# Hidden-tile transposes split into two halves run by a queue across later products, with a second staging plane and a reordered down projection

A Trainium2 kernel in Tile, reviewed for correctness before it was run.

## The reference

~~~python
import math
import jax, jax.numpy as jnp
from jax import lax
import numpy as np
D_MODEL = 2048
BATCH = 1
SEQ = 256
DEPTH = 1
D_MIX = D_MODEL
D_LRU = D_MIX // 2
D_SC = D_MIX - D_LRU
N_LRU_HEADS = 8
LRU_HEAD_DIM = D_LRU // N_LRU_HEADS
N_SC_HEADS = 8
LRU_CONV_WIDTH = 4
SC_CONV_WIDTH = 3
LRU_C = 8.0
D_FF = 5632
FFN_RESIDUAL_SCALE = 0.5
NORM_EPS = 1e-6
D_IN_PROJ = 2 * D_LRU + 3 * D_SC
kernel_name = "hawk_shortconv_macaron_hybrid"
def rms_norm(x, gain):
    xf = x.astype(jnp.float32)
    var = jnp.mean(xf * xf, axis=-1, keepdims=True)
    return (xf * lax.rsqrt(var + NORM_EPS) * gain.astype(jnp.float32)).astype(x.dtype)
def swiglu_ffn(x, w_gate, w_up, w_down):
    return (jax.nn.silu(x @ w_gate) * (x @ w_up)) @ w_down
def causal_depthwise_conv(x, w):
    K = w.shape[0]
    S = x.shape[1]
    xp = jnp.pad(x, ((0, 0), (K - 1, 0), (0, 0)))
    y = xp[:, 0:S] * w[0]
    for k in range(1, K):
        y = y + xp[:, k:k + S] * w[k]
    return y
def _lru_combine(left, right):
    a_l, b_l = left
    a_r, b_r = right
    return a_l * a_r, a_r * b_l + b_r
def rg_lru(x, w_a, b_a, w_i, b_i, lam):
    Bsz, S, W = x.shape
    xh = x.reshape(Bsz, S, N_LRU_HEADS, LRU_HEAD_DIM)
    r = jax.nn.sigmoid(jnp.einsum('bshi,hij->bshj', xh, w_a) + b_a).reshape(Bsz, S, W)
    i = jax.nn.sigmoid(jnp.einsum('bshi,hij->bshj', xh, w_i) + b_i).reshape(Bsz, S, W)
    log_a = -LRU_C * r.astype(jnp.float32) * jax.nn.softplus(-lam.astype(jnp.float32))
    a = jnp.exp(log_a)
    mult = jnp.sqrt(-jnp.expm1(2.0 * log_a))
    u = mult * (i * x).astype(jnp.float32)
    _, h = lax.associative_scan(_lru_combine, (a, u), axis=1)
    return h.astype(x.dtype)
def setup_inputs(seed: int = 0) -> dict:
    key = jax.random.key(seed)
    ks = jax.random.split(key, 32)
    f32 = jnp.float32
    def normal(k, shape, fan_in):
        return jax.random.normal(k, shape, f32) * (fan_in ** -0.5)
    def gain(k, shape):
        return 1.0 + 0.02 * jax.random.normal(k, shape, f32)
    def small(k, shape):
        return 0.01 * jax.random.normal(k, shape, f32)
    L = DEPTH
    a0 = jax.random.uniform(ks[13], (L, D_LRU), f32, 0.9, 0.999) ** (1.0 / LRU_C)
    lru_lambda = jnp.log(a0) - jnp.log1p(-a0)
    return {
        "x": jax.random.normal(ks[0], (BATCH, SEQ, D_MODEL), f32),
        "ffn1_norm": gain(ks[1], (L, D_MODEL)),
        "ffn1_w_gate": normal(ks[2], (L, D_MODEL, D_FF), D_MODEL),
        "ffn1_w_up": normal(ks[3], (L, D_MODEL, D_FF), D_MODEL),
        "ffn1_w_down": normal(ks[4], (L, D_FF, D_MODEL), D_FF),
        "mix_norm": gain(ks[5], (L, D_MODEL)),
        "w_in": normal(ks[6], (L, D_MODEL, D_IN_PROJ), D_MODEL),
        "lru_conv_w": normal(ks[7], (L, LRU_CONV_WIDTH, D_LRU), LRU_CONV_WIDTH),
        "lru_conv_b": small(ks[8], (L, D_LRU)),
        "lru_w_a": normal(ks[9], (L, N_LRU_HEADS, LRU_HEAD_DIM, LRU_HEAD_DIM), LRU_HEAD_DIM),
        "lru_b_a": small(ks[10], (L, N_LRU_HEADS, LRU_HEAD_DIM)),
        "lru_w_i": normal(ks[11], (L, N_LRU_HEADS, LRU_HEAD_DIM, LRU_HEAD_DIM), LRU_HEAD_DIM),
        "lru_b_i": small(ks[12], (L, N_LRU_HEADS, LRU_HEAD_DIM)),
        "lru_lambda": lru_lambda,
        "sc_conv_w": normal(ks[14], (L, SC_CONV_WIDTH, D_SC), SC_CONV_WIDTH),
        "lru_out_norm": gain(ks[15], (L, D_LRU)),
        "sc_out_norm": gain(ks[16], (L, D_SC)),
        "w_out": normal(ks[17], (L, D_MIX, D_MODEL), D_MIX),
        "ffn2_norm": gain(ks[18], (L, D_MODEL)),
        "ffn2_w_gate": normal(ks[19], (L, D_MODEL, D_FF), D_MODEL),
        "ffn2_w_up": normal(ks[20], (L, D_MODEL, D_FF), D_MODEL),
        "ffn2_w_down": normal(ks[21], (L, D_FF, D_MODEL), D_FF),
        "final_norm": gain(ks[22], (D_MODEL,)),
    }
def reference(x, ffn1_norm, ffn1_w_gate, ffn1_w_up, ffn1_w_down, mix_norm, w_in,
              lru_conv_w, lru_conv_b, lru_w_a, lru_b_a, lru_w_i, lru_b_i, lru_lambda,
              sc_conv_w, lru_out_norm, sc_out_norm, w_out,
              ffn2_norm, ffn2_w_gate, ffn2_w_up, ffn2_w_down, final_norm):
    for l in range(DEPTH):
        x = x + FFN_RESIDUAL_SCALE * swiglu_ffn(rms_norm(x, ffn1_norm[l]),
                                                ffn1_w_gate[l], ffn1_w_up[l], ffn1_w_down[l])
        z = rms_norm(x, mix_norm[l]) @ w_in[l]
        o = 0
        lru_x = z[..., o:o + D_LRU]; o += D_LRU
        lru_gate = z[..., o:o + D_LRU]; o += D_LRU
        sc_b = z[..., o:o + D_SC]; o += D_SC
        sc_c = z[..., o:o + D_SC]; o += D_SC
        sc_x = z[..., o:o + D_SC]
        xc = causal_depthwise_conv(lru_x, lru_conv_w[l]) + lru_conv_b[l]
        h = rg_lru(xc, lru_w_a[l], lru_b_a[l], lru_w_i[l], lru_b_i[l], lru_lambda[l])
        y_lru = h * jax.nn.gelu(lru_gate, approximate=True)
        y_sc = sc_b * causal_depthwise_conv(sc_c * sc_x, sc_conv_w[l])
        y = jnp.concatenate([rms_norm(y_lru, lru_out_norm[l]),
                             rms_norm(y_sc, sc_out_norm[l])], axis=-1)
        x = x + y @ w_out[l]
        x = x + FFN_RESIDUAL_SCALE * swiglu_ffn(rms_norm(x, ffn2_norm[l]),
                                                ffn2_w_gate[l], ffn2_w_up[l], ffn2_w_down[l])
    return rms_norm(x, final_norm)
_drawn_inputs = setup_inputs
def setup_inputs(seed=0):
    import zlib
    import numpy as np
    out = dict(_drawn_inputs(seed))
    spreads = {}
    factors = {'ffn1_norm': 4.861,
     'lru_b_a': 49.762,
     'lru_b_i': 30.866,
     'lru_out_norm': 109.378,
     'sc_out_norm': 110.947,
     'ffn2_norm': 27.404,
     'final_norm': 22.639}
    for name, (base, spread) in spreads.items():
        noise = np.random.default_rng([zlib.crc32(name.encode()), seed]).standard_normal(out[name].shape)
        drawn = base * np.exp(spread * noise) if base else spread * noise
        out[name] = __import__('jax').numpy.asarray(drawn.astype(out[name].dtype))
    for name, factor in factors.items():
        out[name] = (out[name] * factor).astype(out[name].dtype)
    return out
~~~

## The kernel before

This version passed the check below.

Parts that the change does not touch are left out, as marked.

~~~python
import math
from collections import deque
from contextlib import ExitStack
import concourse.bass as bass
import concourse.tile as tile
from concourse import mybir
from concourse._compat import with_exitstack
from concourse.masks import make_identity
F32 = mybir.dt.float32
F32R = mybir.dt.float32r
U16 = mybir.dt.uint16
AF = mybir.ActivationFunctionType
ALU = mybir.AluOpType
AX = mybir.AxisListType
P = 128
D = 2048
S = 256
FF = 5632
NT = S // P
KD = D // P
KF = FF // P
CW = 512
NC_D = D // CW
UK = 4
NH = 8
EPS = 1e-6
SQRT_FLOOR = 2.0**-114
class Engine:
# ... lines 29 to 31 left out
    def __getattr__(self, name):
        def call(*args, **kwargs):
            ins = getattr(self.engine, name)(*args, **kwargs)
            return self.tc.keep_in_program_order(ins) if Engine.pinned else ins
        return call
@with_exitstack
def hybrid_block(ctx: ExitStack, tc: tile.TileContext, a: dict, out: bass.AP):
# ... lines 39 to 42 left out
    out = out[0]
    pending = deque()
    owed = [0.0]
    def defer(cost, fn):
        pending.append((cost, fn))
    def flush():
        while pending:
            pending.popleft()[1]()
    def pump(budget):
        owed[0] = min(owed[0], 0.0) + budget
        while pending and owed[0] > 0:
            cost, fn = pending.popleft()
            fn()
            owed[0] -= cost
    const = ctx.enter_context(tc.tile_pool(name="const", bufs=1))
    splits = ctx.enter_context(tc.tile_pool(name="splits", bufs=2))
    bigs = ctx.enter_context(tc.tile_pool(name="bigs", bufs=10))
    stream = ctx.enter_context(tc.tile_pool(name="stream", bufs=1, side="right"))
    raws = ctx.enter_context(tc.tile_pool(name="raws", bufs=3, side="right"))
    work = ctx.enter_context(tc.tile_pool(name="work", bufs=2, side="right"))
    psum = ctx.enter_context(tc.tile_pool(name="psum", bufs=8, space=bass.MemoryType.PSUM))
    def bank(name):
        return psum.tile([P, 512], F32, tag="ps", name=name)
    def f32(ap):
        return ap.bitcast(F32)
    xres = stream.tile([P, NT, D], F32, name="xres")
    def load_x(c):
        cs = slice(c * CW, (c + 1) * CW)
        nc.sync.dma_start(xres[:, :, cs], x[:, cs].rearrange("(t p) d -> p t d", p=P))
    ident = const.tile([P, P], F32, name="ident")
    make_identity(nc, ident)
    ones = const.tile([P, P], F32, name="ones")
    dve.memset(ones, 1.0)
    vec = {}
    def load_vectors(group, name, engine):
        n = sum(g[2] for g in group)
        rows = const.tile([n, P], F32, name=f"rows_{name}")
        cols = const.tile([P, n], F32, name=f"cols_{name}")
# ... lines 81 to 89 left out
        return turn
    first_turn = load_vectors([("ffn1_norm", a["ffn1_norm"][0], 16)], "first", nc.sync)
    load_x(0)
    root = const.tile([P, 1], F32, name="root")
# ... lines 94 to 119 left out
    def big(name):
        return bigs.tile([P, UK, 2 * S], F32R, tag="big", name=name)
    extra = []
    turn_of = {"raw": 0, "split": 0, "hold": False}
    def load(src, name, pieces=((0, UK),), loaded=None, kept=False):
        if kept is None and extra and not turn_of["hold"]:
            turn_of["raw"] += 1
            kept = turn_of["raw"] % 5 > 2
        if kept:
            raw = extra[1].tile([P, UK, CW], F32, tag="kept", name=f"raw_{name}", bufs=2)
        else:
            raw = raws.tile([P, UK, CW], F32, tag="raw", name=f"raw_{name}")
        for i, e in pieces:
            nc.sync.dma_start(raw[:, i:e, :], src[i * P : e * P].rearrange("(j p) c -> p j c", p=P))
            if loaded:
                loaded(i)
        return raw
    def parts_of(raw, name, pieces=((0, 2), (2, UK)), split=None):
        pool, bufs = splits, 2
        if extra:
            turn_of["split"] += 1
            if turn_of["split"] % 3 == 0:
                pool, bufs = extra[0], 1
        hi = pool.tile([P, UK, CW], F32R, tag="hi", name=f"hi_{name}", bufs=bufs)
        lo = pool.tile([P, UK, CW], F32R, tag="lo", name=f"lo_{name}", bufs=bufs)
        for i, e in pieces:
            if split:
                split(i)
            act.copy(hi[:, i:e, :], raw[:, i:e, :])
            if split:
                dve.tensor_tensor(lo[:, i:e, :], raw[:, i:e, :], f32(hi[:, i:e, :]), op=ALU.subtract)
        if not split:
            dve.tensor_tensor(lo, raw, f32(hi), op=ALU.subtract)
        return [(hi[:, j, :], lo[:, j, :]) for j in range(UK)]
    def unit(src, name):
        return parts_of(load(src, name, kept=None), name)
    def stationary(tile, t):
        return [(tile[:, j, t * P : (t + 1) * P], tile[:, j, S + t * P : S + (t + 1) * P]) for j in range(UK)]
    def multiply(targets, blk, apart=False, middle=None):
        more = dict(skip_group_check=True) if apart else {}
        for ps, st, begin, _ in targets:
            for j in range(UK):
                pe.matmul(ps, st[j][0], blk[j][0], start=begin and j == 0, stop=False, **more)
                pe.matmul(ps, st[j][1], blk[j][0], start=False, stop=False, **more)
        if middle:
            middle()
        for ps, st, _, end in targets:
            for j in range(UK):
                pe.matmul(ps, st[j][0], blk[j][1], start=False, stop=end and j == UK - 1, **more)
    class Norm:
        def __init__(self, name, gain):
            self.name, self.gain = name, gain
            self.xT = [None] * (KD // UK)
            self.ss = work.tile([P, NT, NC_D], F32, tag="ss", name=f"ss_{name}")
        def squares(self, c, engines=(act, act), spare=None):
            for t, engine in enumerate(engines):
                x, part = xres[:, t, c * CW : (c + 1) * CW], self.ss[:, t, c : c + 1]
                if engine is dve:
                    dve.scalar_tensor_tensor(spare(), x, 1.0, x, op0=ALU.mult, op1=ALU.mult, accum_out=part)
                else:
                    junk = work.tile([P, CW], F32, tag="junk", name=f"junk_{self.name}_{c}_{t}", bufs=1)
                    act.activation(junk, x, AF.Square, accum_out=part)
        def turn(self, ks):
            for k in ks:
                pt = bank(f"pt_{self.name}_{k}")[:, :S]
                for t in range(NT):
                    pe.transpose(pt[:, t * P : (t + 1) * P], xres[:, t, k * P : (k + 1) * P], ident)
                g = self.gain[:, k : k + 1]
                if k % UK == 0:
                    self.xT[k // UK] = big(f"xT_{self.name}_{k // UK}")
                xT = self.xT[k // UK][:, k % UK, :]
                hi, lo = xT[:, :S], xT[:, S:]
                act.activation(hi, pt, AF.Copy, scale=g)
                dve.scalar_tensor_tensor(lo, pt, g, f32(hi), op0=ALU.mult, op1=ALU.subtract)
        def later(self, c):
            defer(1.6, lambda: self.turn(range(4 * c, 4 * c + 4)))
            defer(0.1, lambda: self.squares(c))
        def factor(self):
            tot = work.tile([P, NT], F32, tag="tot", name=f"tot_{self.name}")
            dve.reduce_sum(tot, self.ss, axis=AX.X)
            self.r = inv_sqrt(tot, D, self.name)
        def rows(self):
            pb = bank(f"pb_{self.name}")
            for t in range(NT):
                dg = work.tile([P, P], F32, tag="diag", name=f"diag_{self.name}_{t}")
                dve.tensor_scalar(dg, ident, self.r[:, t : t + 1], None, op0=ALU.mult)
                pe.matmul(pb[:, t * P : (t + 1) * P], ones, dg, start=True, stop=True)
            self.bc = work.tile([P, S], F32, tag="bc", name=f"bc_{self.name}")
            dve.tensor_copy(self.bc, pb[:, :S])
    def inv_sqrt(tot, n, name, w=NT):
        def t(tag):
            return work.tile([P, w], F32, tag=f"{tag}{w}", name=f"{tag}_{name}")
        v, s, y, q, r = (t(tag) for tag in "vsyqr")
        dve.tensor_scalar(v, tot, 1.0 / n, EPS, op0=ALU.mult, op1=ALU.add)
        act.activation(s, v, AF.Sqrt)
        dve.reciprocal(y, s)
        dve.scalar_tensor_tensor(q, y, -0.5, y, op0=ALU.mult, op1=ALU.mult)
        dve.tensor_tensor(q, q, v, op=ALU.mult)
        dve.scalar_tensor_tensor(r, q, 1.5, y, op0=ALU.add, op1=ALU.mult)
        return r
    def columns(w, c0, xT, name):
        ps = [bank(f"ps_{name}_{f}") for f in range(4)]
        for u in range(KD // UK):
            blk = unit(w[u * UK * P : (u + 1) * UK * P, c0 : c0 + CW], f"{name}_{u}")
            for part in range(2):
                for j in range(UK):
                    x = xT[u][:, j, :]
                    for f in range(4):
                        wf = blk[j][part][:, f * P : (f + 1) * P]
                        if part == 0:
                            pe.matmul(ps[f], wf, x, start=u == 0 and j == 0, stop=False)
                        else:
                            end = u == KD // UK - 1 and j == UK - 1
                            pe.matmul(ps[f][:, :S], wf, x[:, :S], start=False, stop=end)
            pump(1.5)
        return ps
    def product(w, c, us, y, name):
        ps = [bank(f"ps_{name}_{t}") for t in range(NT)]
        cs = slice(c * CW, (c + 1) * CW)
        for i, u in enumerate(us):
            blk = unit(w[u * UK * P : (u + 1) * UK * P, cs], f"{name}_{u}")
            multiply([(ps[t], stationary(y(u), t), i == 0, i == len(us) - 1) for t in range(NT)], blk)
            pump(1.5)
        return ps
    def seven_of(sf, x0, x1, v, spare, parts, steps=None):
        a11, a12, a21, a22 = v[0, 0], v[0, 1], v[1, 0], v[1, 1]
        parts = iter(parts)
        def split(i, q):
            hi, lo = next(parts)
            act.copy(hi, q)
            dve.tensor_tensor(lo, q, f32(hi), op=ALU.subtract)
            sf[i] = [(hi[:, j, :], lo[:, j, :]) for j in range(UK)]
        sf.update({0: stationary(x0, 0), 1: stationary(x1, 0), 3: stationary(x1, 1)})
        dve.tensor_tensor(spare, a21, a22, op=ALU.add)
        split(4, spare)
        def adds():
            dve.tensor_tensor(a21, a11, a21, op=ALU.subtract)
            dve.tensor_tensor(a11, spare, a11, op=ALU.subtract)
        def rest():
            if steps is None:
                adds()
            split(5, a11)
            split(6, a21)
            dve.tensor_tensor(a12, a12, a11, op=ALU.subtract)
            split(2, a12)
        if steps is not None:
            steps.extend((adds, rest))
        return rest
    def quad(tile):
        return tile.rearrange("p (j c) -> p j c", j=UK)
    def seven(w, rows, cols, sf, xs, name, keep, done, between=None, ready=None):
        a, c, e, d = (bank(f"ps_{name}_{n}") for n in "aced")
        def get(u, n, kept=False):
            src = w[u * UK * P : (u + 1) * UK * P, cols[n] : cols[n] + CW]
            return load(src, f"{name}_{u}{n}", kept=kept)
        (r0, r1), two = rows, len(xs) > 1
        w11, first = ready or (get(r0, 0, True), None)
        w12 = get(r0, 1, True)
        b2, w22 = get(xs[0][0], 1), get(r1, 1)
        b3 = get(xs[1][0], 1) if two else None
        a2, w21 = get(xs[0][0], 0), get(r1, 0)
        a3 = get(xs[1][0], 0) if two else None
        def snap(ps, n):
            s = keep(f"{n}_{name}")
            act.copy(s, ps)
            return s
        def product_of(i, raw, ps, begin=False, end=True, blk=None):
            multiply([(ps, sf[i], begin, end)], blk or parts_of(raw, f"{name}_p{i}"), True)
        def usual(i, raw, n, *targets):
            blk = parts_of(raw, f"{name}_x{i}{n}")
            multiply([(ps, stationary(xs[i][1], t), b, z) for ps, t, b, z in targets], blk, True)
        product_of(0, w11, a, True, blk=first)
        s1 = snap(a, "s1")
        dve.tensor_tensor(w11, w12, w11, op=ALU.subtract)
        product_of(4, w11, c, True)
        s5 = snap(c, "s5")
        if between:
            between(0)
        usual(0, b2, 1, (e, 1, True, not two), (c, 0, False, False))
        if between:
            between(1)
        dve.tensor_tensor(w11, w22, w11, op=ALU.subtract)
        product_of(5, w11, a)
        u2 = snap(a, "u2")
        if between:
            between(2)
        if two:
            usual(1, b3, 1, (e, 1, False, True), (c, 0, False, False))
        dve.tensor_tensor(w12, w22, w12, op=ALU.subtract)
        product_of(6, w12, a)
        u3 = snap(a, "u3")
        done(1, 1, e, [u3, s5])
        product_of(2, w22, c)
        done(0, 1, c, [u2])
        usual(0, a2, 0, (d, 0, True, False), (a, 1, False, False))
        dve.tensor_tensor(w11, w21, w11, op=ALU.subtract)
        product_of(3, w11, a, end=not two)
        if two:
            usual(1, a3, 0, (a, 1, False, True), (d, 0, False, False))
        done(1, 0, a, [])
        product_of(1, w21, d)
        done(0, 0, d, [s1])
    def ffn(tag, norm, after, opening=False):
        with (
            tc.tile_pool(name=f"ffn{tag}", bufs=1) as fp,
            tc.tile_pool(name=f"more{tag}", bufs=1, side="right") as mp,
        ):
            extra.extend((fp, mp))
            turn_of["hold"] = True
            wg, wu, wd = (a[f"ffn{tag}_w_{s}"][0] for s in ("gate", "up", "down"))
            def keep(name, dt=F32):
                return fp.tile([P, CW], dt, tag="keep", name=name, bufs=13)
            def plane():
                return fp.tile([P, CW], F32, tag="plane", name=f"plane{tag}", bufs=1)
            hidden = {}
            turned = {}
            def turn_hidden(u, t, h, again):
                if u not in hidden:
                    hidden[u] = big(f"h{tag}_{u}")
                pt = plane()
                mixed = "p (f b) -> p b f"
                flat = "p (b f) -> p b f"
                act.copy(pt.bitcast(U16).rearrange(flat, b=2), h.bitcast(U16).rearrange(mixed, b=2))
                nc.sync.dma_start(
                    h.bitcast(U16).rearrange("p (r c) -> p r c", c=P), pt.bitcast(U16), transpose=True
                )
                act.copy(pt.bitcast(U16).rearrange(mixed, b=2), h.bitcast(U16).rearrange(flat, b=2))
                pt = pt.rearrange("p (j c) -> p j c", j=UK)
                hi = hidden[u][:, :, t * P : (t + 1) * P]
                lo = hidden[u][:, :, S + t * P : S + (t + 1) * P]
                act.copy(hi, pt)
                dve.tensor_tensor(lo, pt, f32(hi), op=ALU.subtract)
                if again:
                    act.copy(quad(h), pt)
                    turned[u, t] = quad(h)
            units, vs, sf, ready = [], {}, {}, []
            def room(u):
                for t in range(NT):
                    vs[t, u] = quad(keep(f"v{tag}_{u}_{t}"))
                return {t: vs[t, u] for t in range(NT)}
            def plain(u, x=None):
                x = f32(norm.xT[u] if x is None else x)
                for t, v in room(u).items():
                    dve.tensor_tensor(
                        v, x[:, :, t * P : (t + 1) * P], x[:, :, S + t * P : S + (t + 1) * P], op=ALU.add
                    )
            def normalise(u):
                if u == len(units):
                    units.append(big(f"x{tag}_{u}"))
                for t in range(NT):
                    hi, lo = (slice(o + t * P, o + (t + 1) * P) for o in (0, S))
                    v = vs[t, u]
                    dve.tensor_tensor(v, v, norm.bc[:, hi].unsqueeze(1).to_broadcast([P, UK, P]), op=ALU.mult)
                    act.copy(units[u][:, :, hi], v)
                    dve.tensor_tensor(units[u][:, :, lo], v, f32(units[u][:, :, hi]), op=ALU.subtract)
            def sums(steps=None):
                if not left:
                    pair = [big(f"xs{tag}_{i}") for i in range(2)]
                    halves = [(b[:, :, o : o + P], b[:, :, o + P : o + S]) for b in pair for o in (0, S)]
                    left.append(seven_of(sf, units[0], units[1], vs, quad(keep(f"spare{tag}")), halves, steps))
                else:
                    left.pop()()
            left = []
            ps = {(m, t): bank(f"ps_{m}{tag}_0_{t}") for m in "gu" for t in range(NT)}
            ws = {"g": wg, "u": wu}
            def first_columns(m, u, **how):
                return load(ws[m][u * UK * P : (u + 1) * UK * P, :CW], f"{m}{tag}_0_{u}", **how)
            def begin():
                Engine.pinned = True
                gain, gps, ups = norm.gain, *([ps[m, t] for t in range(NT)] for m in "gu")
                pieces = ((0, 1), (1, 2), (2, 4))
# ... lines 391 to 393 left out
                raw["u", 0] = first_columns(
                    "u", 0, pieces=((0, 2), (2, 4)), loaded=lambda i: load_x(3) if i == 0 else None
                )
                for m, u in (("g", 1), ("u", 1)):
                    raw[m, u] = first_columns(m, u)
                def splits_of(name):
                    turn_of["split"] += 1
                    pool, bufs = (fp, 1) if turn_of["split"] % 3 == 0 else (splits, 2)
                    hi, lo = (
                        pool.tile([P, UK, CW], F32R, tag=tag, name=f"{tag}_{name}", bufs=bufs) for tag in ("hi", "lo")
# ... lines 404 to 406 left out
                for i, e in pieces:
                    norm.turn(range(i, e))
                    act.copy(hi[:, i:e], rg[:, i:e])
                    dve.tensor_tensor(lo[:, i:e], rg[:, i:e], f32(hi[:, i:e]), op=ALU.subtract)
                for j in range(UK):
                    for t in range(NT):
# ... lines 413 to 415 left out
                        pe.matmul(gps[t], yh, blk[j][1], start=False, stop=j == UK - 1)
                norm.squares(0, (dve, dve), plane)
                for c in (1, 2):
                    norm.squares(c, (dve, act), plane)
                def tokens(u):
                    n = [keep(f"n{tag}_{u}_{t}") for t in range(NT)]
                    for t in range(NT):
                        act.activation(n[t], xres[:, t, u * CW : (u + 1) * CW], AF.Copy, scale=norm.r[:, t : t + 1])
                    return n
                def turned_tokens(u, n):
                    pts = []
                    for j in range(UK):
                        pt = bank(f"pt{tag}_{u}_{j}")[:, :S]
                        for t in range(NT):
                            pe.transpose(pt[:, t * P : (t + 1) * P], n[t][:, j * P : (j + 1) * P], ident)
                        pts.append(pt)
                    return pts
                def high(u, pts):
                    for j, pt in enumerate(pts):
                        act.activation(units[u][:, j, :S], pt, AF.Copy, scale=gain[:, UK * u + j : UK * u + j + 1])
                def low(u, pts):
                    for j, pt in enumerate(pts):
                        g = gain[:, UK * u + j : UK * u + j + 1]
                        hi, lo = units[u][:, j, :S], units[u][:, j, S:]
                        dve.scalar_tensor_tensor(lo, pt, g, f32(hi), op0=ALU.mult, op1=ALU.subtract)
                def targets(banks, u, y):
                    return [(banks[t], stationary(y, t), u == 0, u in (0, 3)) for t in range(NT)]
                def parts(m, u):
                    return parts_of(raw[m, u], f"{m}{tag}_0_{u}", split=lambda i: None)
                def scaled(banks):
                    for t in range(NT):
                        dve.tensor_scalar(banks[t], banks[t], norm.r[:, t : t + 1], None, op0=ALU.mult)
                units.extend(big(f"x{tag}_{u}") for u in range(4))
                ru, (hi, lo, blk) = raw["u", 0], splits_of("u_start")
                act.copy(hi[:, :2], ru[:, :2])
                norm.squares(3, (dve, act), plane)
                norm.factor()
                for j in (2, 3):
                    act.copy(hi[:, j : j + 1], ru[:, j : j + 1])
                dve.tensor_tensor(lo, ru, f32(hi), op=ALU.subtract)
                n, pts = tokens(1), []
                multiply(targets(ups, 0, norm.xT[0]), blk, middle=lambda: pts.extend(turned_tokens(1, n)))
                scaled(gps)
                rg, (hi, lo, blk) = raw["g", 1], splits_of("g_next")
                act.copy(hi[:, :2], rg[:, :2])
                high(1, pts)
                act.copy(hi[:, 2:], rg[:, 2:])
                low(1, pts)
                dve.tensor_tensor(lo, rg, f32(hi), op=ALU.subtract)
                raw["g", 2] = first_columns("g", 2)
                n0 = tokens(0)
                scaled(ups)
                multiply(targets(gps, 1, units[1]), blk, True)
                pts0 = turned_tokens(0, n0)
                blk = parts("u", 1)
# ... lines 471 to 473 left out
                n2, pts2 = tokens(2), []
                multiply(targets(ups, 1, units[1]), blk, True, middle=lambda: pts2.extend(turned_tokens(2, n2)))
                plain(1, units[1])
                plain(0, units[0])
                blk = parts("g", 2)
                raw["g", 3] = first_columns("g", 3)
                high(2, pts2)
                low(2, pts2)
                n3, pts3 = tokens(3), []
                multiply(targets(gps, 2, units[2]), blk, True)
                steps = []
                sums(steps)
                blk = parts("u", 2)
                raw["u", 3] = first_columns("u", 3)
                multiply(targets(ups, 2, units[2]), blk, True, middle=lambda: pts3.extend(turned_tokens(3, n3)))
                blk = parts("g", 3)
                steps[0]()
                high(3, pts3)
                low(3, pts3)
                steps[1]()
                multiply(targets(gps, 3, units[3]), blk, True)
                blk = parts("u", 3)
                w11 = load(wg[: UK * P, CW : 2 * CW], f"g{tag}_first", kept=True)
                ready.append((w11, parts_of(w11, f"g{tag}_first", split=lambda i: None)))
                multiply(targets(ups, 3, units[3]), blk, True)
                Engine.pinned = False
                for t in range(NT):
                    sg = keep(f"sg{tag}_0_{t}")
                    act.activation(sg, gps[t], AF.Silu)
                    dve.tensor_tensor(sg, ups[t], sg, op=ALU.mult)
                    turn_hidden(0, t, sg, False)
            def begin_after():
                follow = {
# ... lines 507 to 512 left out
                for u in range(KD // UK):
                    for m in "gu":
                        blk = parts_of(first_columns(m, u), f"{m}{tag}_0_{u}")
                        multiply([(ps[m, t], stationary(norm.xT[u], t), u == 0, u == 3) for t in range(NT)], blk)
                        pump(1.5)
                        for fn in follow.get((u, m), ()):
                            fn()
                units.append(big(f"x{tag}_3"))
                for t in range(NT):
                    sg = keep(f"sg{tag}_0_{t}")
                    act.activation(sg, ps["g", t], AF.Silu, scale=norm.r[:, t : t + 1])
                    dve.scalar_tensor_tensor(
                        sg, ps["u", t], norm.r[:, t : t + 1], sg, op0=ALU.mult, op1=ALU.mult
                    )
                    turn_hidden(0, t, sg, False)
            (begin if opening else begin_after)()
            xs = list(enumerate(units))[2:]
            turn_of["hold"] = False
            def down(last):
                us = sorted(hidden)
                others, (m, n) = us[:-2], us[-2:]
                end = last and tag == 2
                def update(c, t, *parts):
                    xr = xres[:, t, c * CW : (c + 1) * CW]
                    for p in parts:
                        dve.scalar_tensor_tensor(xr, p, 0.5, xr, op0=ALU.mult, op1=ALU.add)
                    if last:
                        after(c, t)
                side = {c: [bank(f"ps_d{tag}_{m}_{c}_{t}") for t in range(NT)] for c in (0, 3)}
                def add_units(c, units):
                    blks = [
                        (u, unit(wd[u * UK * P : (u + 1) * UK * P, c * CW : (c + 1) * CW], f"d{tag}_{m}_{c}_{u}"))
                        for u in units
                    ]
                    groups = [[0], [1]] if end and units == [n, m] else [[0, 1]]
                    for ts in groups:
                        for u, blk in blks:
                            multiply(
                                [(side[c][t], stationary(hidden[u], t), u == us[0], u == m) for t in ts], blk
                            )
                            pump(1.5 / len(groups))
                    if units[-1] == m:
                        Engine.pinned = end and c == 3
                        for t in range(NT):
                            update(c, t, side[c][t])
                sh, got = {}, {}
                def block_sums():
                    seven_of(
                        sh, hidden[m], hidden[n],
                        {(t, i): turned[u, t] for t in range(NT) for i, u in ((0, m), (1, n))},
                        quad(keep(f"hspare{tag}_{m}")),
                        [[quad(keep(f"hs{tag}_{m}_{i}_{z}", F32R)) for z in range(2)] for i in range(4)],
                    )()
                def add(t, b, ps, tiles):
                    got[t, b] = [ps] + tiles
                    if (0, b) in got and (1, b) in got:
                        for i in range(NT):
                            update(2 - b, i, *got[i, b])
                plan = [(0, [u]) for u in others + [n]] + [(3, [u]) for u in others]
                if len(others) == 1:
                    plan.append((3, [n]))
                plan.append((0, [m]))
                tail = [(3, [n, m])] if end else [(3, [u]) for u in (n, m) if (3, [u]) not in plan]
                for step in plan:
                    add_units(*step)
                block_sums()
                if not last:
                    for step in tail:
                        add_units(*step)
                if tag == 1 and m == 5:
                    prepare()
                seven(wd, (m, n), (2 * CW, CW), sh, [(u, hidden[u]) for u in others], f"d{tag}_{m}", keep, add)
                if last:
                    for step in tail:
                        add_units(*step)
                hidden.clear()
                turned.clear()
            for s in range(5):
                cs = (CW + 2 * s * CW, 2 * CW + 2 * s * CW)
                sg = {}
                def total(ps, tiles):
                    for p in tiles[1:]:
                        dve.tensor_tensor(tiles[0], tiles[0], p, op=ALU.add)
                    if not tiles:
                        return ps
                    dve.tensor_tensor(tiles[0], ps, tiles[0], op=ALU.add)
                    return tiles[0]
                def gate(t, n, ps, tiles):
                    g = total(ps, tiles)
                    sg[t, n] = tiles[0] if tiles else keep(f"z{tag}_{s}")
                    act.activation(sg[t, n], g, AF.Silu)
                def up(t, n, ps, tiles):
                    dve.tensor_tensor(sg[t, n], total(ps, tiles), sg[t, n], op=ALU.mult)
                    turn_hidden(1 + 2 * s + n, t, sg[t, n], s % 2 == 0)
                def meanwhile(i):
                    if s == 0 and not opening and i != 1:
                        (sums, lambda: normalise(3))[i // 2]()
                seven(wg, (0, 1), cs, sf, xs, f"g{tag}_{s}", keep, gate, meanwhile, ready.pop() if ready else None)
                seven(wu, (0, 1), cs, sf, xs, f"u{tag}_{s}", keep, up)
                if s % 2 == 0:
                    down(s == 4)
            extra.clear()
    def small(name):
        return const.tile([P, NH], F32, name=name)
    sp2, hba, hbi = small("sp2"), small("hba"), small("hbi")
    def prepare():
        for t in turns:
            t()
        lam = vec["lru_lambda"]
        m, e, den, sr, s2, pl = (small(f"lam_{n}") for n in ("abs", "exp", "den", "s", "s2", "poly"))
        act.activation(m, lam, AF.Abs)
        act.activation(e, m, AF.Exp, scale=-1.0)
        dve.tensor_scalar(den, e, 2.0, None, op0=ALU.add)
        dve.reciprocal(den, den)
        dve.tensor_tensor(sr, e, den, op=ALU.mult)
        dve.tensor_tensor(s2, sr, sr, op=ALU.mult)
        dve.tensor_scalar(pl, s2, 2.0 / 17, None, op0=ALU.mult)
        for d in (15, 13, 11, 9, 7, 5, 3):
            dve.scalar_tensor_tensor(pl, pl, 2.0 / d, s2, op0=ALU.add, op1=ALU.mult)
        dve.scalar_tensor_tensor(pl, pl, 2.0, sr, op0=ALU.add, op1=ALU.mult)
        dve.tensor_scalar(sp2, lam, -2.0, 0.0, op0=ALU.mult, op1=ALU.max)
# ... lines 634 to 638 left out
    def to_mixer(c, t):
        if t == 0:
            if c == 0:
                held["nm"] = Norm("nm", vec["mix_norm"])
        else:
            held["nm"].later(c)
    ffn(1, n1, to_mixer, True)
    nm = held["nm"]
    with tc.tile_pool(name="mixer", bufs=1) as mp, tc.tile_pool(name="mixw", bufs=2) as mw:
        wgate = {}
        def gate_weights(key, src):
            raw = raws.tile([P, NH, P], F32, tag="raw", name=f"rawgate_{key}")
            nc.sync.dma_start(raw, src.rearrange("h i j -> i h j"))
            both = bigs.tile([P, 2, NH, P], F32R, tag="big", name=f"gate_{key}")
            hi, lo = both[:, 0], both[:, 1]
            act.copy(hi, raw)
            dve.tensor_tensor(lo, raw, f32(hi), op=ALU.subtract)
            wgate[key] = (hi, lo)
        yT = []
        acc = mp.tile([P, 2, S], F32, name="acc")
        bc2 = mp.tile([P, S], F32, name="bc2")
# ... lines 660 to 662 left out
        def tmp(tag, name, w=S, dt=F32, bufs=2):
            return mw.tile([P, w], dt, tag=tag, name=f"{tag}_{name}", bufs=bufs)
        def halves(ps, name):
            b = tmp("half", name, bufs=4)
            act.copy(b, ps[:, S:])
            return b
        def conv_lru(q):
# ... lines 670 to 678 left out
        def gates(q):
            xc = xcs.pop(q)
            xs = tmp("xs", q, 2 * S, F32R)
            act.copy(xs[:, :S], xc)
            dve.tensor_tensor(xs[:, S:], xc, f32(xs[:, :S]), op=ALU.subtract)
            th = {}
            for g, hb in (("a", hba), ("i", hbi)):
                hi, lo = wgate[g]
                pg = bank(f"pgate_{g}_{q}")
                pe.matmul(pg[:, :S], hi[:, q, :], xs[:, :S], start=True, stop=False)
                pe.matmul(pg[:, :S], hi[:, q, :], xs[:, S:], start=False, stop=False)
                pe.matmul(pg[:, :S], lo[:, q, :], xs[:, :S], start=False, stop=True)
                th[g] = tmp(f"th{g}", q, bufs=1)
                act.activation(th[g], pg[:, :S], AF.Tanh, bias=hb[:, q : q + 1], scale=0.5)
            T = hs[q]
# ... lines 694 to 697 left out
        def roots(half):
            T = ts[half]
# ... lines 700 to 716 left out
        def finish(y, k, gain, grp, first):
# ... lines 718 to 720 left out
            if first:
                dve.tensor_copy(ac, sq)
            else:
                dve.tensor_tensor(ac, ac, sq, op=ALU.add)
            hi, lo = yT[k // UK][:, k % UK, :S], yT[k // UK][:, k % UK, S:]
            act.activation(hi, y, AF.Copy, scale=gain)
            dve.scalar_tensor_tensor(lo, y, gain, f32(hi), op0=ALU.mult, op1=ALU.subtract)
        def gelu(q):
            g = gv.pop(q)
# ... lines 730 to 822 left out
        for c in range(NC_D):
            cs = slice(c * CW, (c + 1) * CW)
            for g in range(2):
# ... lines 826 to 828 left out
                if c == 0:
# ... lines 830 to 834 left out
                    tot = work.tile([P, NT], F32, tag="tot", name=f"tot_y{g}")
# ... lines 836 to 841 left out
    fss = const.tile([P, NT, NC_D], F32, name="fss")
    ov = out.rearrange("(t p) d -> p t d", p=P)
    def last(c, t):
        if c == 0 and t == 0:
            held["fin"] = bigs.tile([P, D], F32, tag="big", name="fin")
# ... lines 847 to 851 left out
        junk = work.tile([P, CW], F32, tag="junk", name=f"junk_f_{c}_{t}", bufs=1)
        act.activation(junk, xr, AF.Square, accum_out=part)
        def single(tag):
            return work.tile([P, 1], F32, tag=tag, name=f"{tag}_{t}")
# ... lines 856 to 883 left out
_INS = [
# ... lines 885 to 889 left out
def kernel(**inputs):
# ... lines 891 to 897 left out
    for name in _INS:
        v = _np.ascontiguousarray(inputs[name])
        arrays[f"in_{name}_dram"] = v
        args[name] = nc.dram_tensor(
            f"in_{name}_dram", v.shape, _mybir.dt.from_np(v.dtype), kind="ExternalInput"
        ).ap()
    o = nc.dram_tensor("out_0_dram", (1, S, D), F32, kind="ExternalOutput").ap()
# ... lines 905 to 909 left out
~~~

## The change

The transpose of each hidden tile is cut into a first half (split into two planes of 16-bit halves, and DMA transpose) and a second half (re-interleave and hi/lo split). The second half is emitted three products later, so that the DMA's latency lies under matmul work instead of stalling the scalar engine. A second `plane` buffer lets two tiles be in transit, paid for in part by single-buffering `diag` and `bc`. The down projection is reordered so that units still in transit are used last, and column block 3 is always finished after the seven-product step.

~~~diff
--- before.py
+++ after.py
@@ -154,8 +154,9 @@
     def unit(src, name):
         return parts_of(load(src, name, kept=None), name)
     def stationary(tile, t):
         return [(tile[:, j, t * P : (t + 1) * P], tile[:, j, S + t * P : S + (t + 1) * P]) for j in range(UK)]
+    after_product = []
     def multiply(targets, blk, apart=False, middle=None):
         more = dict(skip_group_check=True) if apart else {}
         for ps, st, begin, _ in targets:
             for j in range(UK):
@@ -165,8 +166,10 @@
             middle()
         for ps, st, _, end in targets:
             for j in range(UK):
                 pe.matmul(ps, st[j][0], blk[j][1], start=False, stop=end and j == UK - 1, **more)
+        for fn in after_product:
+            fn()
     class Norm:
         def __init__(self, name, gain):
             self.name, self.gain = name, gain
             self.xT = [None] * (KD // UK)
@@ -200,12 +203,12 @@
             self.r = inv_sqrt(tot, D, self.name)
         def rows(self):
             pb = bank(f"pb_{self.name}")
             for t in range(NT):
-                dg = work.tile([P, P], F32, tag="diag", name=f"diag_{self.name}_{t}")
+                dg = work.tile([P, P], F32, tag="diag", name=f"diag_{self.name}_{t}", bufs=1)
                 dve.tensor_scalar(dg, ident, self.r[:, t : t + 1], None, op0=ALU.mult)
                 pe.matmul(pb[:, t * P : (t + 1) * P], ones, dg, start=True, stop=True)
-            self.bc = work.tile([P, S], F32, tag="bc", name=f"bc_{self.name}")
+            self.bc = work.tile([P, S], F32, tag="bc", name=f"bc_{self.name}", bufs=1)
             dve.tensor_copy(self.bc, pb[:, :S])
     def inv_sqrt(tot, n, name, w=NT):
         def t(tag):
             return work.tile([P, w], F32, tag=f"{tag}{w}", name=f"{tag}_{name}")
@@ -329,30 +332,49 @@
             wg, wu, wd = (a[f"ffn{tag}_w_{s}"][0] for s in ("gate", "up", "down"))
             def keep(name, dt=F32):
                 return fp.tile([P, CW], dt, tag="keep", name=name, bufs=13)
             def plane():
-                return fp.tile([P, CW], F32, tag="plane", name=f"plane{tag}", bufs=1)
+                return fp.tile([P, CW], F32, tag="plane", name=f"plane{tag}", bufs=2)
             hidden = {}
             turned = {}
-            def turn_hidden(u, t, h, again):
+            mixed, flat = "p (f b) -> p b f", "p (b f) -> p b f"
+            tiles, moving = deque(), deque()
+            def part(u, t, h, again):
+                two = plane()
+                act.copy(two.bitcast(U16).rearrange(flat, b=2), h.bitcast(U16).rearrange(mixed, b=2))
+                nc.sync.dma_start(
+                    h.bitcast(U16).rearrange("p (r c) -> p r c", c=P), two.bitcast(U16), transpose=True
+                )
+                return two
+            def join(two, u, t, h, again):
                 if u not in hidden:
                     hidden[u] = big(f"h{tag}_{u}")
-                pt = plane()
-                mixed = "p (f b) -> p b f"
-                flat = "p (b f) -> p b f"
-                act.copy(pt.bitcast(U16).rearrange(flat, b=2), h.bitcast(U16).rearrange(mixed, b=2))
-                nc.sync.dma_start(
-                    h.bitcast(U16).rearrange("p (r c) -> p r c", c=P), pt.bitcast(U16), transpose=True
-                )
-                act.copy(pt.bitcast(U16).rearrange(mixed, b=2), h.bitcast(U16).rearrange(flat, b=2))
-                pt = pt.rearrange("p (j c) -> p j c", j=UK)
+                act.copy(two.bitcast(U16).rearrange(mixed, b=2), h.bitcast(U16).rearrange(flat, b=2))
+                two = quad(two)
                 hi = hidden[u][:, :, t * P : (t + 1) * P]
                 lo = hidden[u][:, :, S + t * P : S + (t + 1) * P]
-                act.copy(hi, pt)
-                dve.tensor_tensor(lo, pt, f32(hi), op=ALU.subtract)
+                act.copy(hi, two)
+                dve.tensor_tensor(lo, two, f32(hi), op=ALU.subtract)
                 if again:
-                    act.copy(quad(h), pt)
+                    act.copy(quad(h), two)
                     turned[u, t] = quad(h)
+            def turn_hidden(*tile):
+                tiles.append(tile)
+                begin_some()
+            def begin_some():
+                while tiles and len(moving) < 2:
+                    tile = tiles.popleft()
+                    moving.append([0, tile, part(*tile)])
+            def onward():
+                for entry in moving:
+                    entry[0] += 1
+                while moving and moving[0][0] >= 3:
+                    _, tile, two = moving.popleft()
+                    join(two, *tile)
+                begin_some()
+            def on_the_way():
+                return [*tiles, *(entry[1] for entry in moving)]
+            after_product.append(onward)
             units, vs, sf, ready = [], {}, {}, []
             def room(u):
                 for t in range(NT):
                     vs[t, u] = quad(keep(f"v{tag}_{u}_{t}"))
@@ -528,9 +550,9 @@
             (begin if opening else begin_after)()
             xs = list(enumerate(units))[2:]
             turn_of["hold"] = False
             def down(last):
-                us = sorted(hidden)
+                us = sorted(set(hidden) | {tile[0] for tile in on_the_way()})
                 others, (m, n) = us[:-2], us[-2:]
                 end = last and tag == 2
                 def update(c, t, *parts):
                     xr = xres[:, t, c * CW : (c + 1) * CW]
@@ -543,8 +565,9 @@
                     blks = [
                         (u, unit(wd[u * UK * P : (u + 1) * UK * P, c * CW : (c + 1) * CW], f"d{tag}_{m}_{c}_{u}"))
                         for u in units
                     ]
+                    assert not {tile[0] for tile in on_the_way()} & set(units)
                     groups = [[0], [1]] if end and units == [n, m] else [[0, 1]]
                     for ts in groups:
                         for u, blk in blks:
                             multiply(
@@ -567,25 +590,16 @@
                     got[t, b] = [ps] + tiles
                     if (0, b) in got and (1, b) in got:
                         for i in range(NT):
                             update(2 - b, i, *got[i, b])
-                plan = [(0, [u]) for u in others + [n]] + [(3, [u]) for u in others]
-                if len(others) == 1:
-                    plan.append((3, [n]))
-                plan.append((0, [m]))
-                tail = [(3, [n, m])] if end else [(3, [u]) for u in (n, m) if (3, [u]) not in plan]
-                for step in plan:
-                    add_units(*step)
+                for c, u in [(0, u) for u in others + [n]] + [(3, u) for u in others] + [(0, m)]:
+                    add_units(c, [u])
                 block_sums()
-                if not last:
-                    for step in tail:
-                        add_units(*step)
                 if tag == 1 and m == 5:
                     prepare()
                 seven(wd, (m, n), (2 * CW, CW), sh, [(u, hidden[u]) for u in others], f"d{tag}_{m}", keep, add)
-                if last:
-                    for step in tail:
-                        add_units(*step)
+                for units in [[n, m]] if end else [[n], [m]]:
+                    add_units(3, units)
                 hidden.clear()
                 turned.clear()
             for s in range(5):
                 cs = (CW + 2 * s * CW, 2 * CW + 2 * s * CW)
@@ -611,8 +625,9 @@
                 seven(wu, (0, 1), cs, sf, xs, f"u{tag}_{s}", keep, up)
                 if s % 2 == 0:
                     down(s == 4)
             extra.clear()
+            after_product.clear()
     def small(name):
         return const.tile([P, NH], F32, name=name)
     sp2, hba, hbi = small("sp2"), small("hba"), small("hbi")
     def prepare():
~~~

## The check

The check is the build for the chip, then a run in the instruction-level simulator with its race detector on. The run must end, and the outputs must be finite and agree with the reference within bounds. The ways it can end:

A. it passes
B. a data race: two accesses to the same memory (SBUF, PSUM or DRAM) that nothing orders, a PSUM bank conflict among them
C. a semaphore race: a wait that different increments can meet, or an increment or clear that is not ordered with a wait and can change what the wait sees
D. deadlock or hang: instructions wait on each other for ever, whether the build finds the cycle, the simulator stops, or the run times out
E. NaN or inf turns up in an output or on the way
F. wrong values: finite, but they differ from the reference by more than the check allows
G. a read of memory that was never written or still holds another tile's data, or an access out of bounds
H. the build refuses the kernel: no space, an operand or instruction that the hardware rules do not allow, or a check of the builder such as low-precision accumulation
I. the chip stops the program with an error

## The review, before the run

**Queue counts, the main risk.** A hidden unit must be joined before `add_units` or `block_sums` reads it. `onward` runs once per `multiply`, and `join` fires at count 3.
- With two extra units, `seven` makes 11 products: p0, p4, b2, p5, b3, p6, p2, a2, p3, a3, p1.
- In the up pass, `done(1,1)` follows product 6 and `done(0,1)` follows product 7. Those tiles join after products 9 and 10.
- `done(1,0)` follows product 10 and `done(0,0)` follows product 11. At the end `moving` holds unit 1+2s, with t=1 at count 1 and t=0 at count 0.
- `down` at s=0: `us` is [0,1,2], because `set(hidden) | {...on_the_way()}` adds unit 1. The steps are (0,0), (0,2), (3,0), (0,1). The in-transit tiles join after the second and third steps, so (0,1) finds the queue empty.
- At s=2 and s=4 there are two `others`, so the joins land by (0,n), well before (0,m).
- After s=1 the two tiles of unit 3 join at products 2 and 3 of the next gate pass.
- Unit 0, started at the end of `begin` or `begin_after`, joins after product 3 of the first gate pass.
- The new assert in `add_units` never fires, and the queue is empty before `hidden.clear()` and before the pools close. `after_product.clear()` keeps the closure out of the mixer's `product`.

**Plane, 2 slots.** `begin_some` starts a tile only while `len(moving) < 2`, and `onward` joins before it starts more. No more than two planes are live in code order. Both copies in `part` and `join` cover the whole plane, so no unwritten bytes are read.

**h tile.** The order is scalar-engine read, DMA write, scalar-engine read, then an optional rewrite. Each step goes through tile accesses, so Tile orders them. Two transposes may now be in flight, but both are issued from `nc.sync`. The Trainium skill's DMA page describes the corruption hazard as arising between different transposing streams, and this is one stream.

**Keep, 13 slots.** `block_sums` has at most 4 turned + 1 spare + 8 hs = 13, with nothing else in transit, as before. The up pass reaches 4 `sg` + 4 snaps = 8, with the tiles in transit among the `sg`. In the second FFN's first gate pass, sg0 lives until product 3. Even in a generous count of v tiles, spare, sg0, s1 and s5, this stays within 13. Joins do not depend on later keep tiles.

**Bigs, 10 slots.** 4 units + 2 sums + at most 4 hidden = 10. h0 is still first written before x3 in the second FFN.

**PSUM, 8 banks.** side[3] now stays open over `seven` in every `down`, where before it did so only in the last. That is 2 + 4 banks, with side[0] released at its update. `prepare` at m=5 runs with side[3] open but uses its own banks. The accumulation group keeps a whole bank, with `start` on `us[0]` and `stop` on m. Interleaved products in other banks cannot clear its bits.

**Order in column 3.** others, n, m, exactly once each; the final [n, m] case is unchanged. `for units in ...` makes a local in `down`, which does not use the outer list.

**diag and bc at one buffer.** In `rows` the second `dg` waits only for the first matmul, which does not need it. The mixer norm's `bc` should be finished before the second FFN's `rows` writes its own. Mixer lines that might use these tags are not shown.

**Numerics.** The arithmetic and the hi/lo splits are unchanged.

**Least trusted: SBUF space.** The second plane costs 2048 bytes per partition; `diag` gives back 512 and `bc` 1024, so the FFN phase needs 512 bytes more. The large visible pools total about 219 KB of the 224 KiB partition (229,376 bytes), plus work and const tiles of several KB. It is tight, and the limit setting is among the omitted lines. The paired trims look fitted to the space available.

Chances: A 87, B 2, C 1, D 3, E 0.5, F 1.5, G 1, H 3.5, I 0.5.

Forecast: A

## The result

The version passed the check. It also gave the right result on a Trainium2 chip.

## Which parts matter

Each of these was run through the same check:

- the change without its part at lines 169 to 207 (from `class Norm:`) of the kernel before: was refused by the build ("AssertionError:  /   line 658, in hybrid_block: ffn(1, n1, to_mixer, True) /   line 625, in ffn: down(s == 4)")

## Why

The case that decides is the run with lines 169 to 207 left out. That part holds two things: the loop `for fn in after_product: fn()` at the end of `multiply`, and `bufs=1` on `diag` and `bc`. Without it the build stops with an AssertionError reached from `down(s == 4)`.

The code explains this. Nothing else calls `onward`, so no tile would ever reach `join`. The opening `turn_hidden(0, t, sg, False)` calls put both tiles of unit 0 into `moving`. The first `add_units(0, [0])` would then meet `assert not {tile[0] for tile in on_the_way()} & set(units)`. The innermost frame is not printed, but this is the only visible assert that the omission makes false there.

**Joined before use.** With the loop in place, joins are counted in `multiply` calls.
- `seven` with two extra units makes eleven. In the up pass the first two tiles start after calls six and seven and join after nine and ten. The last two start after ten and eleven.
- So `down` at s=0 begins with unit 1 at counts 1 and 0. Steps (0,0), (0,2) and (3,0) raise these to 2 and 1, then 3 and 2, then 3 for the last. The step (0,1) finds the queue empty.
- At s=2 `us` is [3,4,5,6] and unit 5 is in transit. Its tiles join at (0,4) and (0,6), before (0,5) and before `block_sums` reads `turned`.

**The unit list.** `us = sorted(set(hidden) | {tile[0] for tile in on_the_way()})` is needed. By reading, `sorted(hidden)` alone would give [0,2] at s=0, so `others` would be empty and `m` would be 0; `block_sums` would then look up `turned[0, 0]`, which is never made, because unit 0 is turned with `again` False. Not run.

**Planes.** `while tiles and len(moving) < 2` allows two tiles in transit, and `bufs=2` gives each a slot. `onward` joins before `begin_some` starts another. With one slot, the second tile's first `act.copy` would need the plane that the first tile's later `join` still reads and writes. Not run.

**Order on one tile.** In `part` the scalar engine reads `h` and writes `two`, then the DMA reads `two` and writes `h`. In `join` the scalar engine reads `h` back. All are tile accesses, so Tile orders them across the products that now lie between.

**PSUM.** `side[3]` now stays open over `seven` in every `down`: two banks plus `seven`'s four, with `side[0]` already consumed by `update`. That fits eight. Each accumulation has a whole bank, and column 3 still takes every unit once, with `u == us[0]` first and `u == m` last.

**Space.** The second plane adds 2048 bytes per partition; `diag` and `bc` return 1536. The build accepted the net 512.

The left-out run removed the loop and the trims together, and the assertion accounts for the refusal. Whether the trims are needed is therefore open. No run shows a threshold other than 3, or whether the change is faster.

## On a chip

The Trainium skill's page "DMA: Bandwidth & Descriptors" warns that transposes in flight from different streams can silently corrupt each other. The code issues all of these hidden-tile transposes from `nc.sync`, one stream, and the chip run reported above gave the right result. Nothing shown tells how many chip runs were made or how long they took.

## The review in hindsight

The review reached the right letter. The deciding step was its count of `multiply` calls: eleven in `seven`, the two late tiles at counts 1 and 0, and both joined before (0,1) at s=0 and before (0,m) later.

The left-out run supports the concern behind that count. With the calls to `onward` gone, the build fails with an AssertionError inside `down`, which is where the review placed the guard.

Its least trusted place, SBUF space, was accepted by the build. Its estimate of 512 extra bytes per partition follows from the tile shapes. The left-out run does not test that point, because the missing calls account for the refusal before the smaller `diag` and `bc` can be judged.

## What to carry to other kernels

When work is split and its second half is driven by a counter, count the calls from each start to the first reader, for the shortest path and for every loop trip. Check whether a list built from finished items must also include those in transit. An assert at the reader, as here, turns a missed drain into a refusal by the build. When a run leaves out two edits together, credit its failure only to the edit that explains the message.
